# A change to a kernel

A Trainium2 kernel in raw Bass. Each change is traced through the code before it is run; then its result is given, and at the end why.

## The inputs

From the reference program:

~~~python
D_MODEL = 1024
BATCH = 1
SEQ = 512
DEPTH = 1
CHUNK = 64
ROPE_THETA = 10000.0
NORM_EPS = 1e-6
HEAD_DIM = 64
DA_HEADS = 4
DA_V_DIM = 2 * HEAD_DIM
Q_BLOCK = 128
SW_Q_HEADS = 8
SW_KV_HEADS = 2
WINDOW = 128
WINDOW_CHUNKS = WINDOW // CHUNK
DA_Q = DA_HEADS * 2 * HEAD_DIM
DA_K = DA_HEADS * 2 * HEAD_DIM
DA_V = DA_HEADS * DA_V_DIM
SW_Q = SW_Q_HEADS * HEAD_DIM
SW_K = SW_KV_HEADS * HEAD_DIM
SW_V = SW_KV_HEADS * HEAD_DIM
IN_WIDTH = DA_Q + DA_K + DA_V + SW_Q + SW_K + SW_V
DA_WIDTH = DA_V
SW_WIDTH = SW_Q
N_BRANCHES = 2
N_EXPERTS = 64
TOP_K = 8
N_GROUPS = 8
TOPK_GROUPS = 4
EXPERT_FF = 256
SHARED_FF = 256
ROUTED_SCALE = 2.5
MOE_BLOCK = 128
ADA_PARTS = 6
kernel_name = "hybrid_diffattn_swa_sink_moe_adaln"
_drawn_inputs = setup_inputs
def setup_inputs(seed: int = 0) -> dict:
    key = jax.random.key(seed)
    ks = jax.random.split(key, 32)
    f32 = jnp.float32
    def nrm(k, shape, scale):
        return jax.random.normal(k, shape, f32) * scale
    L, D = DEPTH, D_MODEL
    offsets = jax.random.randint(ks[2], (BATCH, 1), 0, 8192, dtype=jnp.int32)
    return {
        'x': nrm(ks[0], (BATCH, SEQ, D), 1.0),
        'c': nrm(ks[1], (BATCH, D), 1.0),
        'positions': offsets + jnp.arange(SEQ, dtype=jnp.int32)[None, :],
        'norm1_g': 1.0 + nrm(ks[3], (L, D), 0.1),
        'norm2_g': 1.0 + nrm(ks[4], (L, D), 0.1),
        'w_ada': nrm(ks[5], (L, D, ADA_PARTS * D), 0.5 * D ** -0.5),
        'b_ada': nrm(ks[6], (L, ADA_PARTS * D), 0.02),
        'w_in': nrm(ks[7], (L, D, IN_WIDTH), D ** -0.5),
        'b_in': nrm(ks[8], (L, IN_WIDTH), 0.02),
        'da_lambda': nrm(ks[9], (L, 4, HEAD_DIM), 0.1),
        'da_norm_g': 1.0 + nrm(ks[10], (L, DA_V_DIM), 0.1),
        'sw_sinks': nrm(ks[11], (L, SW_Q_HEADS), 1.0),
        'w_branch_a': nrm(ks[12], (L, DA_WIDTH, D), DA_WIDTH ** -0.5),
        'w_branch_b': nrm(ks[13], (L, SW_WIDTH, D), SW_WIDTH ** -0.5),
        'w_gate': nrm(ks[14], (L, D, N_BRANCHES * D), D ** -0.5),
        'b_gate': nrm(ks[15], (L, N_BRANCHES * D), 0.02),
        'w_out': nrm(ks[16], (L, D, D), D ** -0.5),
        'w_router': nrm(ks[17], (L, D, N_EXPERTS), D ** -0.5),
        'router_bias': nrm(ks[18], (L, N_EXPERTS), 0.01),
        'w_exp_gate': nrm(ks[19], (L, N_EXPERTS, D, EXPERT_FF), D ** -0.5),
        'w_exp_up': nrm(ks[20], (L, N_EXPERTS, D, EXPERT_FF), D ** -0.5),
        'w_exp_down': nrm(ks[21], (L, N_EXPERTS, EXPERT_FF, D), EXPERT_FF ** -0.5),
        'w_sh_gate': nrm(ks[22], (L, D, SHARED_FF), D ** -0.5),
        'w_sh_up': nrm(ks[23], (L, D, SHARED_FF), D ** -0.5),
        'w_sh_down': nrm(ks[24], (L, SHARED_FF, D), SHARED_FF ** -0.5),
        'final_norm_g': 1.0 + nrm(ks[25], (D,), 0.1),
    }
def setup_inputs(seed=0):
    import zlib
    import numpy as np
    out = dict(_drawn_inputs(seed))
    spreads = {}
    factors = {'b_in': 2.745, 'da_lambda': 5.59, 'sw_sinks': 8.0, 'b_gate': 23.271}
    for name, (base, spread) in spreads.items():
        noise = np.random.default_rng([zlib.crc32(name.encode()), seed]).standard_normal(out[name].shape)
        drawn = base * np.exp(spread * noise) if base else spread * noise
        out[name] = jnp.asarray(drawn.astype(out[name].dtype))
    for name, factor in factors.items():
        out[name] = (out[name] * factor).astype(out[name].dtype)
    return out
~~~

## The kernel

This version passes the check below. Parts that the changes do not touch are left out, as marked.

~~~python
import math
from contextlib import ExitStack
import concourse.bass as bass
from concourse import mybir
ALU = mybir.AluOpType
# ... lines 6 to 11 stand in the diff
D = 1024
S = 512
KD = D // P
TT = S // P
# ... lines 16 to 20 left out
N_EXP = 64
# ... lines 22 to 26 left out
SLOTS = 128
MAX_OVER = 31
ROUTED_SCALE = 2.5
EPS = 1e-6
# ... lines 31 to 36 stand in the diff
TWO_PI_C = 2 * math.pi - TWO_PI_A - TWO_PI_B
ROUND = 1.5 * 2 ** 23
PI_IN = 3.1415925
# ... lines 40 to 44 left out
UNROLL = 8
DEPTH = 4
AHEAD = 5
# ... lines 48 to 66 left out
def psum_tiles():
    tiles = [("ada", u, "D") for u in range(8)]
    tiles += [("qk", j, "A") for j in range(8)]
    tiles += [("v", j, "D") for j in range(4)]
    tiles += [("qk", j, "A") for j in range(8, 13)]
    tiles += [("v", 4, "D"), ("v", 5, "D")]
# ... lines 73 to 79 stand in the diff
          w_sg_d, w_su_d, w_sd_d, fng_d, inv_freq_d, out_d):
    units = weight_units()
    unit_no = {(kind, u): n for n, (kind, u, _, _) in enumerate(units)}
    by_vector = [u for u in range(24) if u not in DIRECT]
    products = [n for n, u in enumerate(units) if u[0] != "ada"]
    def fills(n, s):
        return sum(1 for u in units[:n + 1] if u[2] == s)
    tiles = psum_tiles()
    tile_no = {(k, i): n for n, (k, i, _) in enumerate(tiles)}
# ... lines 89 to 92 left out
    for kind, _, _ in att:
# ... lines 94 to 100 left out
    with ExitStack() as ctx:
        def sb(name, cols, dt=F32):
            return ctx.enter_context(nc.sbuf_tensor(name, [P, cols], dt))
        def sem(name):
            return ctx.enter_context(nc.semaphore(name))
# ... lines 106 to 115 left out
        hT = sb("hT", KD * S)[:, :].rearrange("p (k s) -> p k s", k=KD)
        m_lo, m_hi = map(by_k, same_space(("m_lo", KD * S), ("m_hi", KD * S)))
        G = sb("G", 16 * S)
        O = sb("O", 8 * S)
# ... lines 120 to 148 left out
        y_sb = G[:, TT * D + 2 * D:TT * D + 4 * D].rearrange("p (b d) -> p b d", b=2)
        y_bufs = [y_sb[:, 0, :], y_sb[:, 1, :], xg[:, 0, :], xg[:, 1, :]]
        kdup = xg[:, 0, 0:S]
        o_da = O[:, 0:4 * S].rearrange("p (i h v) -> p i h v", i=TT, h=DA_HEADS)
        o_sw = O[:, 4 * S:8 * S].rearrange("p (i h v) -> p i h v", i=TT, h=SW_HEADS)
        mixed = O[:, 0:2 * S].rearrange("p (b s) -> p b s", b=2)
        junk2 = O[:, 2 * S:4 * S]
        sg = O[:, 2 * S:3 * S]
        which = O[:, 2 * S:6 * S].rearrange("p (i e) -> p i e", i=32)
        TE = TT * N_EXP
        def rt(n, width=TE):
            return O[:, 4 * S + n * TE:4 * S + n * TE + width]
        def te(a):
            return a.rearrange("p (t e) -> p t e", t=TT)
# ... lines 163 to 172 stand in the diff
        tri8 = sb("tri8", 64)
# ... lines 174 to 180 stand in the diff
        lam = gates[:, 7, 0:256]
        at = [0]
        def col(n):
# ... lines 184 to 191 left out
        tok1, dest1 = col(4), col(4)
        denom, rden = col(4), col(4)
        dag = col(1)
# ... lines 195 to 201 stand in the diff
        acc_ready = sem("acc_ready")
        landed = [sem(f"landed{s}") for s in range(12)]
        consts, ident_ready = sem("consts"), sem("ident_ready")
# ... lines 205 to 207 left out
        xn_ready, xT_done, xT_free = sem("xn_ready"), sem("xT_done"), sem("xT_free")
        h_ready, h_hi_ready, h_lo_ready = sem("h_ready"), sem("h_hi_ready"), sem("h_lo_ready")
        w_hi_ready, w_lo_ready = sem("w_hi_ready"), sem("w_lo_ready")
# ... lines 211 to 217 stand in the diff
        s_done, max_ready, exp_done, p_ready = sem("s_done"), sem("max_ready"), sem("exp_done"), sem("p_ready")
        pT_done, pT_ready, pv_done, o_ready = sem("pT_done"), sem("pT_ready"), sem("pv_done"), sem("o_ready")
        sq_done, da_std, da_scaled = sem("sq_done"), sem("da_std"), sem("da_scaled")
        yT_done, y_hi_ready, y_lo_ready = sem("yT_done"), sem("y_hi_ready"), sem("y_lo_ready")
        fng_in = sem("fng_in")
        merged_b, merged = sem("merged_b"), sem("merged")
        x2_ready = sem("x2_ready")
# ... lines 225 to 237 stand in the diff
        y_in = [sem(f"y_in{b}") for b in range(3)]
        x3_ready, rs3_ready, sum_step = sem("x3_ready"), sem("rs3_ready"), sem("sum_step")
# ... lines 240 to 242 left out
        def freed(eng, n):
            if n >= 2:
                owner = tiles[n - 2][2]
                count = sum(1 for t in tiles[:n - 1] if t[2] == owner)
                eng.wait_ge(free_a if owner == "A" else free_d, count)
        def last_tile(kind, u):
            if kind == "in":
                return tile_no["v", 2 * u - 7] if u in (4, 5) else tile_no["v", 5] if u == 8 else tile_no["qk", 2 * u + 1 if u < 4 else 2 * u - 3]
# ... lines 251 to 255 left out
        def slot_left(eng, n, s):
# ... lines 257 to 259 left out
            before = [m for m in range(n) if s in units[m][2:]]
# ... lines 261 to 264 left out
            if kind == "ada" and u in DIRECT:
                eng.wait_ge(tile_done, tile_no["ada", u] + 1)
            elif kind == "ada":
                eng.wait_ge(acc_ready, by_vector.index(u) + 1)
            else:
                eng.wait_ge(tile_done, last_tile(kind, u) + 1)
# ... lines 271 to 279 left out
        def as_k(s, k):
            return slot(s).rearrange("p (k f) -> p k f", k=k)
        @block.sync
        def _(sp):
# ... lines 284 to 288 left out
            src = {
# ... lines 290 to 292 left out
            for n, (kind, u, q, _) in enumerate(units):
# ... lines 294 to 299 left out
                else:
                    w, width = src[kind]
                    dram = w[:, u * width:(u + 1) * width].rearrange("(k p) n -> p k n", p=P)
                sp.dma_start(as_k(q, dram.shape[1]), dram).then_inc(landed[q], 16)
            sp.wait_ge(tile_done, tile_no["branch", 15] + 1)
            for t in range(TT):
                sp.dma_start(x_sb[:, t, :], x_d[t * P:(t + 1) * P, :]).then_inc(x_in[t], 16)
            def load_shared(q, w, k):
                sp.dma_start(as_k(q, k), w.rearrange("(k p) n -> p k n", p=P)).then_inc(landed[q], 16)
            def load_gate_up(e, j):
                q = 3 * (j % DEPTH)
                sp.dma_start(as_k(q, KD), expert_unit(w_eg_d, e)).then_inc(landed[q], 16)
                sp.dma_start(as_k(q + 1, KD), expert_unit(w_eu_d, e)).then_inc(landed[q + 1], 16)
            def load_down(e, j):
                q = 3 * (j % DEPTH) + 2
                sp.dma_start(as_k(q, KF), expert_unit(w_ed_d, e)).then_inc(landed[q], 16)
# ... lines 316 to 318 left out
            sp.wait_ge(tile_done, tile_no["out", 2 * TT - 1] + 1)
# ... lines 320 to 323 left out
            sp.wait_ge(tile_done, tile_no["sh_up", 0] + 1)
# ... lines 325 to 340 left out
            n_over = sp.value_load(over_i[0:1, 32:33], min_val=0, max_val=MAX_OVER)
# ... lines 342 to 366 left out
        def _(pool):
            steps = 0
            def step(ins):
                nonlocal steps
                steps += 1
                ins.then_inc(pool_step, 1)
                pool.wait_ge(pool_step, steps)
# ... lines 374 to 378 left out
            pool.sem_inc(ident_ready, 1)
# ... lines 380 to 403 left out
            for dst, part in ((gate_b, 2), (gate2_b, 5)):
                pool.dma_start(dst[:, :], b_ada_d[part * D:(part + 1) * D].partition_broadcast(P)).then_inc(late_in, 16)
            pool.dma_start(wr, w_router_d.rearrange("(k p) e -> p k e", p=P)).then_inc(late_in, 16)
            def lo_weights(d):
                _, _, q, hi = units[products[d]]
                pool.wait_ge(w_hi_ready, d + 1)
                pool.tensor_tensor(split[q][:, :], slot(q), split[hi][:, :].bitcast(F32), ALU.subtract).then_inc(w_lo_ready, 1)
# ... lines 411 to 413 left out
            for m in range(KD):
# ... lines 415 to 417 left out
                pool.tensor_tensor(m_lo[:, m, :], gates[:, m, :], m_hi[:, m, :].bitcast(F32), ALU.subtract).then_inc(m_lo_ready, 1)
# ... lines 419 to 429 left out
            def gather(e, j):
                pool.wait_ge(idx_ready, e + 1)
# ... lines 432 to 445 left out
            pool.wait_ge(tile_done, tile_no["out", 2 * TT - 1] + 1)
# ... lines 447 to 456 left out
            n_over = pool.value_load(over_i[0:1, 32:33], min_val=0, max_val=MAX_OVER)
# ... lines 458 to 475 left out
            pool.sem_inc(over_done, 1)
        @block.scalar
        def _(act):
# ... lines 479 to 487 left out
            act.activation(rs1, ss1, ACT.Sqrt, bias=eps, scale=1.0 / D).then_inc(std_ready, 1)
# ... lines 489 to 503 left out
            for k in range(KD):
# ... lines 505 to 507 left out
                act.activation(h_hi[:, k, :], hT[:, k, :], ACT.Copy).then_inc(h_hi_ready, 1)
# ... lines 509 to 514 left out
            def empty_qk(j):
# ... lines 516 to 518 left out
                act.wait_ge(tile_done, n + 1)
# ... lines 520 to 553 left out
            def probs_turned(u, n):
# ... lines 555 to 559 left out
                act.activation(pT[:, n % 2, 0:nb * P], bank(T_BANK)[:, 0:nb * P], ACT.Copy).then_inc(pT_ready, 1)
            def gate_tile(j):
                n = tile_no["gate", j]
                act.wait_ge(tile_done, n + 1)
# ... lines 564 to 605 left out
            for t in range(TT):
# ... lines 607 to 611 left out
                act.activation(rs2[:, t:t + 1], ss2[:, t:t + 1], ACT.Sqrt, bias=eps, scale=1.0 / D).then_inc(std_ready, 1)
# ... lines 613 to 621 left out
            act.activation(scores, bank(5)[:, 0:TE], ACT.Sigmoid).then_inc(scores_ready, 1)
            def shared_gate(k):
                n = tile_no["sh_gate", k]
                act.wait_ge(tile_done, n + 1)
                act.activation(sg, bank(n % 2), ACT.Silu).then_inc(free_a, 1)
            shared_gate(0)
            def turn_x(e, b):
                act.wait_ge(xgT_done, e + 1)
                for k in range(KD // 2, KD):
                    ins = act.activation(xgT[:, b, k, :], bank(4, 2)[:, k * P:(k + 1) * P], ACT.Identity,
                                         bias=mod[:, 3 * KD + k:3 * KD + k + 1], scale=a2[:, k:k + 1])
                ins.then_inc(xgT_act, 1)
# ... lines 634 to 637 left out
            def weigh(e, y, w):
                act.wait_ge(dn_done, e + 1)
                act.activation(y[:, 0:S], bank(0), ACT.Copy, scale=w)
                act.activation(y[:, S:D], bank(1), ACT.Copy, scale=w).then_inc(y_ready, 1)
# ... lines 642 to 660 left out
            n_over = act.value_load(over_i[0:1, 32:33], min_val=0, max_val=MAX_OVER)
# ... lines 662 to 676 left out
            for t in range(TT):
# ... lines 678 to 682 left out
                act.activation(rs3[:, t:t + 1], ss3[:, t:t + 1], ACT.Sqrt, bias=eps, scale=1.0 / D).then_inc(std3_ready, 1)
        @block.vector
        def _(dve):
            steps = [0]
            def step(ins):
                ins.then_inc(dve_step, 1)
                steps[0] = steps[0] + 1
            def settle():
                dve.wait_ge(dve_step, steps[0])
# ... lines 692 to 718 left out
            def ada_sum(u):
# ... lines 720 to 724 left out
                if b >= 2:
                    dve.wait_ge(tile_done, tile_no["ada", by_vector[b - 2]] + 1)
                for k in range(KD):
# ... lines 728 to 730 left out
                    else:
                        dve.wait_ge(dve_step, steps[0] - 1)
# ... lines 733 to 735 left out
                dve.tensor_tensor(accs[:, b % 2, 0, :], accs[:, b % 2, 0, :], accs[:, b % 2, 1, :],
                                  ALU.add).then_inc(acc_ready, 1)
            def ada_tile(u):
                n = tile_no["ada", u]
                dve.wait_ge(tile_done, n + 1)
                if u // 4 in (2, 5):
                    g = (gate_b if u // 4 == 2 else gate2_b)[:, u % 4 * 256:(u % 4 + 1) * 256]
                    dve.tensor_tensor(g, g, bank(n % 2)[:, 0:256], ALU.add).then_inc(free_d, 1)
                else:
                    dve.tensor_tensor(mod[:, 2 * u:2 * u + 2], bank(n % 2)[:, 0:2],
                                      cols[:, ROW_ADA + 2 * u:ROW_ADA + 2 * u + 2], ALU.add).then_inc(free_d, 1)
# ... lines 747 to 769 left out
            dve.wait_ge(free_d, 8)
# ... lines 771 to 774 left out
            for k in range(KD + 1):
                if k < KD:
                    dve.tensor_scalar(hT[:, k, :], hT[:, k, :], a1[:, k:k + 1], part(0)[:, k:k + 1],
                                      ALU.mult, ALU.add).then_inc(h_ready, 1)
                if k:
                    dve.wait_ge(h_hi_ready, k)
                    dve.tensor_tensor(h_lo[:, k - 1, :], hT[:, k - 1, :], h_hi[:, k - 1, :].bitcast(F32),
                                      ALU.subtract).then_inc(h_lo_ready, 1)
# ... lines 783 to 789 left out
            dve.tensor_reduce(lam_s, lp, AX_X, ALU.add).then_inc(lam_ready, 1)
# ... lines 791 to 797 left out
            def row_max(u):
# ... lines 799 to 824 left out
                dve.tensor_tensor(pairs(s[:, 12:16]), sink, pairs(s[:, 0:4]), ALU.subtract).then_inc(max_ready, 1)
            def combine(u):
# ... lines 827 to 829 left out
                if kind == "da":
# ... lines 831 to 836 left out
                    dve.scalar_tensor_tensor(out=p0, in0=p0, scalar=s[:, 6:7], in1=p1, op0=ALU.mult,
                                             op1=ALU.add).then_inc(p_ready, 1)
# ... lines 839 to 843 left out
            def out_rows(u):
# ... lines 845 to 847 left out
                if kind == "da":
                    dve.tensor_copy(o_da[:, i, h, :], bank(O_BANK)[:, 0:P]).then_inc(o_ready, 1)
# ... lines 850 to 856 left out
            for kind, j, _ in [t for t in tiles if t[0] in ("qk", "v")]:
                n = tile_no[kind, j]
                if kind == "qk":
                    count = sum(1 for t in tiles[:n + 1] if t[2] == "A")
# ... lines 861 to 864 left out
                    dve.tensor_tensor(qk[:, j, :], qk[:, j, :], swapped[:, j % 2, :], ALU.add).then_inc(roped, 1)
# ... lines 866 to 869 left out
                dve.wait_ge(tile_done, n + 1)
                if j < 4:
                    c, t0 = 256 * (j // 2), 2 * (j % 2)
                    dve.tensor_tensor(v_sb[:, t0:t0 + 2, c:c + 256], bank(n % 2).rearrange("p (t c) -> p t c", t=2),
                                      bias_v[:, c:c + 256].unsqueeze(1).broadcast_to([P, 2, 256]),
                                      ALU.add).then_inc(free_d, 1)
                else:
                    t0 = 2 * (j - 4)
                    dve.tensor_tensor(v_sb[:, t0:t0 + 2, 512:640],
                                      bank(n % 2).rearrange("p (t c) -> p t c", t=2)[:, :, 128:256],
                                      bias_v[:, 512:640].unsqueeze(1).broadcast_to([P, 2, P]),
                                      ALU.add).then_inc(free_d, 1)
# ... lines 882 to 895 left out
            for u in range(NU):
# ... lines 897 to 905 left out
                if u == NU - 1:
# ... lines 907 to 910 left out
                    dve.tensor_tensor(oda, oda, rsq.unsqueeze(2).broadcast_to([P, 16, P]), ALU.mult).then_inc(da_scaled, 1)
                out_rows(u)
            dve.wait_ge(free_d, sum(1 for t in tiles[:tile_no["ada", 23] + 1] if t[2] == "D"))
# ... lines 914 to 924 left out
            for j in range(16):
                n = tile_no["branch", j]
                m, b = j // 2, j % 2
                dve.wait_ge(tile_done, n + 1)
                dve.scalar_tensor_tensor(out=gates[:, 8 * b + m, :], in0=gates[:, 8 * b + m, :], scalar=1.0,
                                         in1=bank(n % 2), op0=ALU.add, op1=ALU.mult).then_inc(free_d, 1)
                if b:
                    count = sum(1 for t in tiles[:n + 1] if t[2] == "D")
                    dve.wait_ge(free_d, count)
                    dve.tensor_tensor(gates[:, m, :], gates[:, m, :], gates[:, 8 + m, :], ALU.add).then_inc(merged, 1)
# ... lines 935 to 942 left out
            def turned2(t):
                dve.wait_ge(xT_done, 2 * TT + 2 * t + 1)
                for k in range(KD // 2):
                    ins = dve.tensor_scalar(hT[:, k, t * P:(t + 1) * P], bank(2)[:, k * P:(k + 1) * P], a2[:, k:k + 1],
                                            part(3)[:, k:k + 1], ALU.mult, ALU.add)
                ins.then_inc(h2_dve, 1)
            for t in range(TT):
                for half in range(2):
                    n = tile_no["out", 2 * t + half]
                    dve.wait_ge(tile_done, n + 1)
                    step(dve.tensor_tensor(mixed[:, half, :], bank(n % 2), gate_b[:, half * S:(half + 1) * S], ALU.mult))
                    settle()
                    dve.sem_inc(free_d, 1)
                    dve.wait_ge(x_in[t], 32)
                    xs = x_sb[:, t, half * S:(half + 1) * S]
                    ins = dve.tensor_tensor(xs, xs, mixed[:, half, :], ALU.add)
                    step(ins) if half == 0 else ins.then_inc(x2_ready, 1)
                    if t and half == 0:
# ... lines 961 to 966 stand in the diff
            for g in range(TT * N_GRP):
                ins = dve.max(top8[:, 8 * g:8 * g + 8], choice[:, 8 * g:8 * g + 8])
            step(ins)
            settle()
            best = top8.rearrange("p (g k) -> p g k", k=8)
            gsc, grank = over_f[:, 0:32], over_f[:, 32:64]
            step(dve.tensor_tensor(gsc.unsqueeze(2), best[:, :, 0:1], best[:, :, 1:2], ALU.add))
# ... lines 974 to 976 left out
            rival = gsc.rearrange("p (t h) -> p t h", t=TT).unsqueeze(2).broadcast_to([P, TT, 8, 8])
            own = gsc.rearrange("p (t g) -> p t g", t=TT).unsqueeze(3).broadcast_to([P, TT, 8, 8])
            dve.tensor_tensor(tgg(masked), rival, own, ALU.is_gt)
            step(dve.tensor_tensor(tgg(replaced), rival, own, ALU.is_equal))
# ... lines 981 to 1001 left out
            for t in range(TT):
                ins = dve.match_replace(te(replaced)[:, t, :], top8[:, 8 * t:8 * t + 8], te(masked)[:, t, :], 2 * MASKED)
            step(ins)
            settle()
            dve.tensor_tensor(chosen, replaced, masked, ALU.not_equal).then_inc(chosen_ready, 1)
            dve.wait_ge(chosen_ready, 1)
            step(dve.tensor_tensor(masked, scores, chosen, ALU.mult))
            for t in range(TT):
                ins = dve.tensor_tensor_scan(te(cum)[:, t, :], ones[:, 0:N_EXP], te(chosen)[:, t, :], 0.0, ALU.mult, ALU.add)
            step(ins)
            settle()
            step(dve.tensor_reduce(denom, te(masked), AX_X, ALU.add))
# ... lines 1014 to 1024 stand in the diff
                m = tile_no["sh_gate", k]
                dve.wait_ge(free_a, sum(1 for t in tiles[:m + 1] if t[2] == "A"))
# ... lines 1027 to 1041 stand in the diff
            slots4 = iota_s[:, :].unsqueeze(1).broadcast_to([P, TT, SLOTS])
            def one_hot(e, b):
                if not isinstance(e, int) or e >= 2:
# ... lines 1045 to 1061 stand in the diff
                    ins = dve.tensor_scalar(xgT[:, b, k, :], bank(4, 2)[:, k * P:(k + 1) * P], a2[:, k:k + 1],
                                            mod[:, 3 * KD + k:3 * KD + k + 1], ALU.mult, ALU.add)
                ins.then_inc(xgT_dve, 1)
            def gate_up(e, b):
                dve.wait_ge(silu_ready, e + 1)
                h = hact[:, b, :, :].rearrange("p k s -> p (k s)")
                dve.tensor_tensor(h, h, bank(2 + b)[:, KF * SLOTS:2 * KF * SLOTS], ALU.mult).then_inc(hact_ready, 1)
            def overflow_list(part):
                if part == 0:
                    step(dve.tensor_scalar(over, counts, float(SLOTS), None, ALU.is_gt))
                    settle()
                    for m in (2, 3):
                        step(dve.scalar_tensor_tensor(out=over, in0=counts, scalar=float(m * SLOTS), in1=over,
                                                      op0=ALU.is_gt, op1=ALU.add))
# ... lines 1076 to 1082 left out
                elif part == 2:
                    step(dve.tensor_reduce(over_f[:, 64:96], which, AX_X, ALU.add))
                    settle()
                    step(dve.tensor_copy(over_i[:, 0:32], over_f[:, 64:96]))
                elif part == 3:
                    step(dve.tensor_tensor(which, which, over.unsqueeze(1).broadcast_to([P, 32, N_EXP]), ALU.mult))
                elif part == 4:
                    step(dve.tensor_reduce(over_f[:, 0:32], which, AX_X, ALU.add))
                    settle()
                    step(dve.tensor_tensor(over_f[:, 0:32], iota_s[:, 0:32], over_f[:, 0:32], ALU.subtract))
                    settle()
                    dve.tensor_scalar(over_f[:, 0:32], over_f[:, 0:32], float(SLOTS), float(SLOTS), ALU.mult,
                                      ALU.add).then_inc(over_list, 1)
            def over_one_hot(i, b):
                e = dve.value_load(over_i[0:1, bass.ds(i, 1)], min_val=0, max_val=N_EXP - 1)
# ... lines 1098 to 1106 stand in the diff
                    if last and j >= UNROLL - 3:
                        for m in (0, 1):
                            at_j = j - (UNROLL - 3) - m
                            if at_j in (0, 1):
                                with dve.If(m < n_over):
                                    if at_j == 0:
# ... lines 1113 to 1119 stand in the diff
                        indices(e + AHEAD, (j + AHEAD) % UNROLL)
                    if not last or j + 1 < UNROLL:
                        gate_up(e + 1, (j + 1) % 2)
                    if not last or j + 2 < UNROLL:
                        dve.wait_ge(gu_done, e + 1)
                        turn_x(e + 2, j % 2)
                    if not last or j + AHEAD + 1 < UNROLL:
                        one_hot(e + AHEAD + 1, (j + AHEAD + 1) % 2)
                    if isinstance(i, int) and i == 0:
                        overflow_list(j)
            turn_x(0, 0)
            turn_x(1, 1)
# ... lines 1132 to 1147 stand in the diff
                    for u in range(DEPTH):
                        i = DEPTH * ii + u
                        with dve.If(i < n_over):
# ... lines 1151 to 1157 stand in the diff
                                turn_x(N_EXP + i + 1, (u + 1) % 2)
            total = O[:, 0:D]
            sums = 0
# ... lines 1161 to 1167 left out
            for t in range(TT):
# ... lines 1169 to 1172 left out
                dve.tensor_reduce(total, rows_k, AX_X, ALU.add).then_inc(summed, 1)
                dve.wait_ge(summed, t + 1)
                for half in range(2):
# ... lines 1176 to 1178 left out
                    dve.tensor_tensor(th, th, bank(4 + n % 4), ALU.add).then_inc(sd_free, 1)
# ... lines 1180 to 1183 left out
                dve.tensor_tensor(x_sb[:, t, :], x_sb[:, t, :], total, ALU.add).then_inc(x3_ready, 1)
# ... lines 1185 to 1188 left out
        def _(pe):
# ... lines 1190 to 1200 left out
            pe.transpose(bank(O_BANK)[:, 0:ROWS], rows[0:ROWS, :], ident[0:ROWS, 0:ROWS]).then_inc(rows_T, 1)
# ... lines 1202 to 1211 left out
            def ada(u):
                n = tile_no["ada", u]
                freed(pe, n)
                if u in DIRECT:
# ... lines 1216 to 1221 left out
                    mm.then_inc(tile_done, 1)
# ... lines 1223 to 1226 left out
                if u // 4 in (2, 5):
                    mm = pe.matmul(bank(n % 2)[:, 0:256], ones[:, :], acc, start=True, stop=True)
                else:
                    for c in range(2):
                        mm = pe.matmul(bank(n % 2)[:, c:c + 1], acc[:, c * P:(c + 1) * P], ones[:, 0:1],
                                       start=True, stop=True)
                mm.then_inc(tile_done, 1)
# ... lines 1234 to 1238 left out
            pe.wait_ge(cact_ready, 1)
            ada(2)
            turn(2, 0)
# ... lines 1242 to 1250 stand in the diff
                if half != 1:
                    freed(pe, n)
                w = [part[:, :].rearrange("p (k f) -> p k f", k=ks) for part in w]
                for k in range(ks) if half is None else range(half * ks // 2, (half + 1) * ks // 2):
                    if n == tile_no["qk", 0]:
                        pe.wait_ge(h_lo_ready, k + 1)
                    mm = three(bank(n % 2), [part[:, k, c * P:(c + 1) * P] for part in w],
                               [part[:, k0 + k, :] for part in x], k == 0, k == ks - 1)
                if half == 0:
                    return
                mm.then_inc(tile_done, 1)
            def h_tile(kind, j, unit, c):
                product_tile(tile_no[kind, j], weights(*unit), c, (h_hi, h_lo), 0, KD)
# ... lines 1264 to 1285 left out
            for u in range(9):
                if u in (4, 5, 8):
# ... lines 1288 to 1292 left out
                    for half in range(2):
# ... lines 1294 to 1301 left out
                        mm.then_inc(tile_done, 1)
# ... lines 1303 to 1342 left out
            pe.wait_ge(free_d, v_count)
# ... lines 1344 to 1360 left out
            for n in range(8):
# ... lines 1362 to 1365 left out
                src = O[:, 4 * S:8 * S] if n < 4 else O[:, 0:4 * S]
# ... lines 1367 to 1393 left out
            for t in range(TT):
                for half in range(2):
# ... lines 1396 to 1405 left out
                    mm.then_inc(tile_done, 1)
# ... lines 1407 to 1412 left out
            pe.wait_ge(logits_ready, TT)
            for t in range(TT):
# ... lines 1415 to 1444 stand in the diff
                tokens(e, e % 2)
            def turn_tokens(e, x):
# ... lines 1447 to 1451 left out
            def gate_up(e, b, q):
                pe.wait_ge(xgT_dve, e + 1)
                pe.wait_ge(xgT_act, e + 1)
                for c in range(2):
                    w = as_k(q + c, KD)
                    for m in range(KF):
                        o = (KF * c + m) * SLOTS
# ... lines 1459 to 1480 left out
            def gate_up_expert(e, i, j):
                arrived(i, j, 0)
                arrived(i, j, 1)
                gate_up(e, j % 2, 3 * (j % DEPTH))
# ... lines 1485 to 1487 left out
            def pe_pass(i, last=False, n_over=None):
                for j in range(UNROLL):
                    e = UNROLL * i + j
                    if last and j >= UNROLL - 2:
                        m = j - UNROLL + 2
                        with pe.If(m < n_over):
                            over_tokens(m, m)
                    if not last or j + AHEAD < UNROLL:
                        tokens(e + AHEAD, (j + AHEAD) % 2)
                    if not last or j + 1 < UNROLL:
                        past(pe, hact_ready, e)
                        gate_up_expert(e + 1, i, j + 1)
                    if not last or j + 2 < UNROLL:
                        turn_expert(e + 2, i, j + 2)
# ... lines 1502 to 1510 stand in the diff
            n_over = pe.value_load(over_i[0:1, 32:33], min_val=0, max_val=MAX_OVER)
            pe_pass(N_EXP // UNROLL - 1, True, n_over)
# ... lines 1513 to 1515 left out
            with pe.If(0 < n_over):
# ... lines 1517 to 1520 left out
            shared_tiles(1, 0)
            pe.wait_ge(hs_ready, KF)
            with pe.Fori(0, OVER_PASSES) as ii:
                with pe.If(DEPTH * ii < n_over):
# ... lines 1525 to 1539 left out
            pe.wait_ge(xgT_dve, n_over + N_EXP)
            pe.wait_ge(xgT_act, n_over + N_EXP)
# ... lines 1542 to 1584 left out
~~~

## The check

Each version is built for the chip and then run in the instruction-level simulator with its race detector on. The run must end, and the outputs must be finite and agree with the reference within bounds. A version can fail by a data race, a semaphore race, a deadlock, NaN or inf, wrong values, a read of memory that it has not written, or a refusal by the build. The simulator fills memory that was never written with NaN and refuses most reads of bytes that still belong to an earlier tile.

## Change 1, to the kernel above

~~~diff
--- before.py
+++ after.py
@@ -6,6 +6,7 @@
 ACT = mybir.ActivationFunctionType
 F32 = mybir.dt.float32
 F32R = mybir.dt.float32r
+BF16 = mybir.dt.bfloat16
 I32 = mybir.dt.int32
 AX_X = mybir.AxisListType.X
 P = 128
@@ -31,6 +32,7 @@
 LAMBDA_INIT = 0.8 - 0.6 * math.exp(-0.3 * 0)
 SCALE = HD ** -0.5
 MASKED = -1e30
+PARTS = 7
 SKIP = 1e6
 TWO_PI_A = 6.28125
 TWO_PI_B = round((2 * math.pi - TWO_PI_A) * 2 ** 20) / 2 ** 20
@@ -73,7 +75,7 @@
     tiles += [(k, u, "A" if k == "gate" else "D") for k, u in gate_tiles()]
     tiles += [("branch", j, "D") for j in range(16)]
     tiles += [("out", j, "D") for j in range(2 * TT)]
-    tiles += [("sh_gate", 0, "A"), ("sh_up", 0, "D"), ("rank", 0, "D"), ("sh_gate", 1, "A"), ("sh_up", 1, "D")]
+    tiles += [("sh_gate", 0, "A"), ("sh_up", 0, "D"), ("sh_gate", 1, "A"), ("sh_up", 1, "D")]
     return tiles
 def build(nc, x_d, c_d, pos_d, n1_d, n2_d, w_ada_d, b_ada_d, w_in_d, b_in_d, lam_d, dag_d, sinks_d,
           w_ba_d, w_bb_d, w_gate_d, b_gate_d, w_out_d, w_router_d, r_bias_d, w_eg_d, w_eu_d, w_ed_d,
@@ -163,10 +165,11 @@
         scores, choice, masked, replaced = rt(0), rt(1), rt(2), rt(3)
         chosen, cum, rank_m = rt(4), rt(5), rt(6)
         logits_T = rt(4, 2 * TE)
-        top8 = O[:, 0:TE]
-        Z = O[:, TE:4 * TE].rearrange("p (t e c) -> p t e c", t=TT, c=3)
-        onehot = sb("onehot", 2 * TT * SLOTS)[:, :].rearrange("p (b t s) -> p b t s", b=2, t=TT)
-        accs = onehot.rearrange("p b t s -> p (b t s)").rearrange("p (b a c) -> p b a c", b=2, a=2)
+        top8 = O[:, 3 * S:3 * S + TE]
+        Z = O[:, 0:TE * PARTS // 2].bitcast(BF16).rearrange("p (t e c) -> p t e c", t=TT, c=PARTS)
+        sums_onehot = sb("sums_onehot", 4 * 256)
+        onehot = sums_onehot[:, 0:TT * SLOTS].bitcast(BF16).rearrange("p (b t s) -> p b t s", b=2, t=TT)
+        accs = sums_onehot[:, :].rearrange("p (b a c) -> p b a c", b=2, a=2)
         iota_s = sb("iota_s", SLOTS)
         upper = sb("upper", P)
         ones = sb("ones", P)
@@ -174,7 +177,7 @@
         rbias = sb("rbias", N_EXP)
         idx_i = ctx.enter_context(nc.sbuf_tensor("idx_i", [P, 2 * UNROLL], I32))
         idx_w = sb("idx_w", UNROLL)
-        idx_f = sb("idx_f", 2 * 3)
+        idx_f = sb("idx_f", 4)
         over_i = ctx.enter_context(nc.sbuf_tensor("over_i", [P, 40], I32))
         over_f = sb("over_f", 3 * 32)
         att_s = sb("att_s", 2 * 24)
@@ -195,7 +198,7 @@
         psum = ctx.enter_context(nc.psum_tensor("psum", [P, 8 * 512], F32))
         def bank(b, n=1):
             return psum[:, b * 512:(b + n) * 512]
-        T_BANK, O_BANK, IDX_BANK = 6, 7, 6
+        T_BANK, O_BANK, IDX_BANK, RANK_BANK = 6, 7, 6, 7
         kdup_ready = sem("kdup_ready")
         x_in = [sem(f"x_in{t}") for t in range(TT)]
         rows_in, pos_in, misc_in, late_in = sem("rows_in"), sem("pos_in"), sem("misc_in"), sem("late_in")
@@ -211,7 +214,7 @@
         m_hi_ready, m_lo_ready = sem("m_hi_ready"), sem("m_lo_ready")
         h2_dve, h2_act = sem("h2_dve"), sem("h2_act")
         logits_done, logits_ready, logits_turned = sem("logits_done"), sem("logits_ready"), sem("logits_turned")
-        scores_ready = sem("scores_ready")
+        scores_ready, rank_done = sem("scores_ready"), sem("rank_done")
         ang_ready, rope_ready = sem("ang_ready"), sem("rope_ready")
         tile_done, free_a, free_d = sem("tile_done"), sem("free_a"), sem("free_d")
         roped, v_ready, lam_ready, lam_exp = sem("roped"), sem("v_ready"), sem("lam_ready"), sem("lam_exp")
@@ -225,13 +228,14 @@
         xn2_stored = [sem(f"xn2_stored{t}") for t in range(2)]
         chosen_ready, routed = sem("chosen_ready"), sem("routed")
         sg_ready, hs_ready = sem("sg_ready"), sem("hs_ready")
-        oh_ready, idx_done, idx_ready = sem("oh_ready"), sem("idx_done"), sem("idx_ready")
+        oh_ready, idx_done, idx_ready, idx_step = sem("oh_ready"), sem("idx_done"), sem("idx_ready"), sem("idx_step")
         gathered = [sem(f"gathered{b}") for b in range(DEPTH)]
         xgT_done, xgT_dve, xgT_act = sem("xgT_done"), sem("xgT_dve"), sem("xgT_act")
         gu_done, dn_done = sem("gu_done"), sem("dn_done")
         silu_ready, hact_ready = sem("silu_ready"), sem("hact_ready")
         y_ready = sem("y_ready")
         scattered = [sem(f"scattered{b}") for b in range(DEPTH)]
+        z_ready = sem("z_ready")
         over_list, over_done = sem("over_list"), sem("over_done")
         ov_landed = [sem(f"ov_landed{q}") for q in range(6)]
         sd_done, sd_free = sem("sd_done"), sem("sd_free")
@@ -961,6 +965,10 @@
                         turned2(t - 1)
                 norm2(t)
             turned2(TT - 1)
+            tok_bc = tok1.unsqueeze(2).broadcast_to([P, TT, N_EXP])
+            dve.tensor_copy(Z[:, :, :, 0], tok_bc).then_inc(z_ready, 1)
+            dve.wait_ge(z_ready, 1)
+            step(dve.tensor_tensor(Z[:, :, :, 2], tok_bc, Z[:, :, :, 0], ALU.subtract))
             dve.wait_ge(scores_ready, 1)
             step(dve.tensor_tensor(te(choice), te(scores), rbias[:, :].unsqueeze(1).broadcast_to([P, TT, N_EXP]), ALU.add))
             settle()
@@ -1014,11 +1022,20 @@
             step(dve.tensor_tensor(cum, cum, chosen, ALU.subtract))
             settle()
             step(dve.reciprocal(rden, denom))
-            step(dve.tensor_copy(Z[:, :, :, 0], tok1.unsqueeze(2).broadcast_to([P, TT, N_EXP])))
-            step(dve.tensor_tensor(Z[:, :, :, 1], te(cum), dest1.unsqueeze(2).broadcast_to([P, TT, N_EXP]), ALU.add))
-            settle()
-            step(dve.scalar_tensor_tensor(out=Z[:, :, :, 2], in0=te(masked), scalar=ROUTED_SCALE,
+            step(dve.tensor_tensor(te(cum), te(cum), dest1.unsqueeze(2).broadcast_to([P, TT, N_EXP]), ALU.add))
+            settle()
+            step(dve.scalar_tensor_tensor(out=te(masked), in0=te(masked), scalar=ROUTED_SCALE,
                                           in1=rden.unsqueeze(2).broadcast_to([P, TT, N_EXP]), op0=ALU.mult, op1=ALU.mult))
+            step(dve.tensor_copy(Z[:, :, :, 1], te(cum)))
+            settle()
+            step(dve.tensor_copy(Z[:, :, :, 4], te(masked)))
+            step(dve.tensor_tensor(Z[:, :, :, 3], te(cum), Z[:, :, :, 1], ALU.subtract))
+            settle()
+            step(dve.tensor_tensor(te(masked), te(masked), Z[:, :, :, 4], ALU.subtract))
+            settle()
+            step(dve.tensor_copy(Z[:, :, :, 5], te(masked)))
+            settle()
+            step(dve.tensor_tensor(Z[:, :, :, 6], te(masked), Z[:, :, :, 5], ALU.subtract))
             def shared_act(k):
                 n = tile_no["sh_up", k]
                 dve.wait_ge(tile_done, n + 1)
@@ -1027,15 +1044,13 @@
                 dve.tensor_tensor(hsT[k], sg, bank(n % 2), ALU.mult).then_inc(hs_ready, 1)
                 dve.wait_ge(hs_ready, k + 1)
                 dve.sem_inc(free_d, 1)
-            shared_act(0)
-            n = tile_no["rank", 0]
-            dve.wait_ge(tile_done, n + 1)
+            dve.wait_ge(rank_done, 1)
             counts, over, cum_o = cum[:, 0:64], cum[:, 64:128], cum[:, 128:192]
-            step(dve.scalar_tensor_tensor(out=rank_m, in0=bank(n % 2)[:, 0:TE], scalar=1.0, in1=chosen, op0=ALU.add, op1=ALU.mult))
-            step(dve.tensor_copy(counts, bank(n % 2)[:, TE:TE + N_EXP]))
-            settle()
-            dve.sem_inc(free_d, 1)
+            step(dve.scalar_tensor_tensor(out=rank_m, in0=bank(RANK_BANK)[:, 0:TE], scalar=1.0, in1=chosen,
+                                          op0=ALU.add, op1=ALU.mult))
+            settle()
             step(dve.tensor_scalar(rank_m, rank_m, 1.0, None, ALU.subtract))
+            step(dve.tensor_copy(counts, bank(RANK_BANK)[:, TE:TE + N_EXP]))
             settle()
             def column(e):
                 return te(rank_m)[:, :, bass.ds(e, 1)].broadcast_to([P, TT, SLOTS])
@@ -1045,17 +1060,20 @@
                     dve.wait_ge(idx_done, e - 1)
                 dve.tensor_tensor(onehot[:, b, :, :], slots4, column(e), ALU.is_equal).then_inc(oh_ready, 1)
             def indices(e, j):
-                v = bank(IDX_BANK)[:, 0:3]
+                v = bank(IDX_BANK)[:, 0:PARTS]
                 dve.wait_ge(idx_done, e + 1)
-                step(dve.tensor_scalar(idx_f[:, 0:2], v[:, 0:2], 0.0, SKIP, ALU.is_equal, ALU.mult))
-                settle()
-                dve.tensor_copy(idx_w[:, j:j + 1], v[:, 2:3])
-                dve.scalar_tensor_tensor(out=idx_i[:, 2 * j:2 * j + 2], in0=v[:, 0:2], scalar=-1.0, in1=idx_f[:, 0:2],
+                dve.tensor_scalar(idx_f[:, 0:2], v[:, 0:2], 0.0, SKIP, ALU.is_equal, ALU.mult).then_inc(idx_step, 1)
+                dve.wait_ge(idx_step, 2 * e + 1)
+                dve.tensor_tensor(idx_f[:, 0:2], idx_f[:, 0:2], v[:, 0:2], ALU.add).then_inc(idx_step, 1)
+                dve.tensor_reduce(idx_w[:, j:j + 1], v[:, 4:7], AX_X, ALU.add)
+                dve.wait_ge(idx_step, 2 * e + 2)
+                dve.scalar_tensor_tensor(out=idx_i[:, 2 * j:2 * j + 2], in0=v[:, 2:4], scalar=-1.0, in1=idx_f[:, 0:2],
                                          op0=ALU.add, op1=ALU.add).then_inc(idx_ready, 1)
             one_hot(0, 0)
             for e in range(AHEAD):
                 one_hot(e + 1, (e + 1) % 2)
                 indices(e, e)
+            shared_act(0)
             def turn_x(e, b):
                 dve.wait_ge(xgT_done, e + 1)
                 for k in range(KD // 2):
@@ -1098,9 +1116,6 @@
                 dve.wait_ge(idx_done, N_EXP - 1 + i)
                 dve.scalar_tensor_tensor(out=onehot[:, b, :, :], in0=slots4, scalar=over_f[:, bass.ds(i, 1)],
                                          in1=column(e), op0=ALU.add, op1=ALU.is_equal).then_inc(oh_ready, 1)
-            def over_indices(i, u, before):
-                steps[0] = i + before
-                indices(N_EXP + i, u)
             def dve_pass(i, last=False, n_over=None):
                 for j in range(UNROLL):
                     e = UNROLL * i + j
@@ -1113,7 +1128,7 @@
                                         over_one_hot(m, m)
                                     else:
                                         dve.wait_ge(scattered[m], 16 * (RINGS - 1))
-                                        over_indices(m, m, all_steps)
+                                        indices(N_EXP + m, m)
                     if not last or j + AHEAD < UNROLL:
                         q = j + AHEAD - UNROLL
                         past(dve, scattered[q % DEPTH], 16 * (UNROLL // DEPTH * i + q // DEPTH + 1))
@@ -1132,16 +1147,10 @@
             gate_up(0, 0)
             passes = N_EXP // UNROLL - 1
             dve_pass(0)
-            before = steps[0] - UNROLL
             with dve.Fori(1, passes) as i:
-                steps[0] = UNROLL * i + before
                 dve_pass(i)
-            steps[0] = before + UNROLL * passes
             n_over = dve.value_load(over_i[0:1, 32:33], min_val=0, max_val=MAX_OVER)
-            all_steps = before + N_EXP - AHEAD
             dve_pass(passes, True, n_over)
-            with dve.If(0 < n_over):
-                turn_x(N_EXP, 0)
             shared_act(1)
             with dve.Fori(0, OVER_PASSES) as ii:
                 with dve.If(DEPTH * ii < n_over):
@@ -1151,7 +1160,7 @@
                             with dve.If(i + 2 < n_over):
                                 over_one_hot(i + 2, u % 2)
                                 dve.wait_ge(scattered[(u + 2) % DEPTH], 16 * (ii + RINGS + (u + 2) // DEPTH))
-                                over_indices(i + 2, (u + 2) % DEPTH, all_steps)
+                                indices(N_EXP + i + 2, (u + 2) % DEPTH)
                             gate_up(N_EXP + i, u % 2)
                             with dve.If(i + 1 < n_over):
                                 dve.wait_ge(gu_done, N_EXP + i)
@@ -1242,9 +1251,11 @@
             turn(3, 0)
             for u in range(3, 8):
                 ada(u)
-            def dense(n, w, c, rhs, ks):
+            def dense(n, w, c, rhs, ks, between=None):
                 freed(pe, n)
                 for k in range(ks):
+                    if between and k == ks // 2:
+                        between()
                     mm = pe.matmul(bank(n % 2), w[:, k, c * P:(c + 1) * P], rhs(k), start=(k == 0), stop=(k == ks - 1))
                 mm.then_inc(tile_done, 1)
             def product_tile(n, w, c, x, k0, ks, half=None):
@@ -1415,30 +1426,29 @@
                 mm = pe.transpose(bank(5)[:, t * N_EXP:(t + 1) * N_EXP], logits_T[0:N_EXP, t * P:(t + 1) * P],
                                   ident[0:N_EXP, 0:N_EXP])
             mm.then_inc(logits_turned, 1)
-            def shared_tiles(k, q):
+            def shared_tiles(k, q, between=None):
                 for c, kind in enumerate(("sh_gate", "sh_up")):
-                    dense(tile_no[kind, k], as_k(q + c, KD), k, lambda k: hT[:, k, :], KD)
+                    dense(tile_no[kind, k], as_k(q + c, KD), k, lambda k: hT[:, k, :], KD, between if c else None)
+            def ranks():
+                def add(lhs, to, src, width, first, last):
+                    return pe.matmul(bank(RANK_BANK)[:, to * N_EXP:(to + width) * N_EXP], lhs[:, :],
+                                     chosen[:, src * N_EXP:(src + width) * N_EXP], start=first, stop=last)
+                pe.wait_ge(chosen_ready, 1)
+                add(upper, 0, 0, TT, True, False)
+                for d in range(1, TT):
+                    add(ones, d, 0, TT - d, False, d == TT - 1)
+                for t in range(TT):
+                    mm = add(ones, TT, t, 1, t == 0, t == TT - 1)
+                mm.then_inc(rank_done, 1)
             for q in (9, 10):
                 pe.wait_ge(landed[q], 16 * (fills(len(units), q) + 1))
-            shared_tiles(0, 9)
-            n = tile_no["rank", 0]
-            freed(pe, n)
-            pe.wait_ge(chosen_ready, 1)
-            def ranks(lhs, to, src, width, first, last):
-                return pe.matmul(bank(n % 2)[:, to * N_EXP:(to + width) * N_EXP], lhs[:, :],
-                                 chosen[:, src * N_EXP:(src + width) * N_EXP], start=first, stop=last)
-            ranks(upper, 0, 0, TT, True, False)
-            for d in range(1, TT):
-                ranks(ones, d, 0, TT - d, False, d == TT - 1)
-            for t in range(TT):
-                mm = ranks(ones, TT, t, 1, t == 0, t == TT - 1)
-            mm.then_inc(tile_done, 1)
+            shared_tiles(0, 9, ranks)
             def tokens(e, b, payload=None):
                 pe.wait_ge(oh_ready, e + 1)
                 past(pe, idx_ready, e)
                 z = Z[:, :, bass.ds(e if payload is None else payload, 1), :]
                 for t in range(TT):
-                    mm = pe.matmul(bank(IDX_BANK)[:, 0:3], onehot[:, b, t, :],
+                    mm = pe.matmul(bank(IDX_BANK)[:, 0:PARTS], onehot[:, b, t, :],
                                    z[:, t, :, :].rearrange("p a c -> p (a c)"), start=(t == 0), stop=(t == TT - 1))
                 mm.then_inc(idx_done, 1)
             for e in range(AHEAD):
@@ -1502,9 +1512,9 @@
                     arrived(i, j, 2)
                     down(e, j % 2, 3 * (j % DEPTH) + 2)
             turn_expert(0, 0, 0)
+            gate_up_expert(0, 0, 0)
             turn_expert(1, 0, 1)
-            gate_up_expert(0, 0, 0)
-            pe.wait_ge(free_d, sum(1 for t in tiles[:tile_no["rank", 0] + 1] if t[2] == "D"))
+            pe.wait_ge(hs_ready, 1)
             pe_pass(0)
             with pe.Fori(1, N_EXP // UNROLL - 1) as i:
                 pe_pass(i)
~~~

### Trace

1. The diff, hunk by hunk.
- Names: `BF16`, `PARTS = 7`. Tiles: `("rank", 0, "D")` leaves the list.
- Buffers: `top8` to `O[3*S:3*S+TE]`; `Z` bf16 with 7 columns at `O[0:TE*PARTS//2]`; `sums_onehot` of 1024 words holds `accs` and a bf16 `onehot`; `idx_f` shrinks to 4. `RANK_BANK = 7`.
- Semaphores: `rank_done`, `idx_step`, `z_ready` are added.
- Vector: Z columns 0 and 2 are made early, the others as bf16 parts later; ranks come from bank 7; `indices` uses `idx_step`; `shared_act(0)` moves behind the first indices; `over_indices` and the step bookkeeping go; `If(0 < n_over): turn_x(N_EXP, 0)` goes; the overflow loop calls `indices` directly.
- PE: `dense` takes `between`; `ranks()` runs inside tile `sh_up 0`; payload width is `PARTS`; `gate_up_expert(0, 0, 0)` precedes `turn_expert(1, 0, 1)`; `wait_ge(hs_ready, 1)` replaces a `free_d` wait.

2. Memory of the new layout. S = 512, TE = 4*64 = 256. Z takes 256*7/2 = 896 words, O[0:896]. `top8` is O[1536:1792], `sg` is O[1024:1536], `rt(0)` starts at O[2048]. Nothing live overlaps. `mixed` is O[0:1024], and Z column 0 is now written right after `turned2(TT - 1)`. Is `mixed` still being read? Its last reader is the Vector add that increments `x2_ready`, earlier on the same queue, and `turned2` waits on transposes of the normalised rows that follow from it. `junk2` covers O[1024:2048]; `top8` is written after `scores_ready`, which follows the norms. `onehot` needs 2*4*128 = 1024 bf16 = 512 words, inside 1024; `accs` needs 2*2*256 = 1024. These close. The wait that makes `tok1` ready is left out.

3. Z's values. Column 0 is a bf16 copy of `tok1`, ordered by `z_ready` before column 2 takes the remainder. Columns 1 and 3 do the same for `cum + dest1`; 4, 5 and 6 split the weight in three. Is each read behind a settle? `te(cum)` is settled before column 1 is copied, column 1 before column 3, column 4 before `masked` is reduced, column 5 before column 6. The last Z write is stepped, and the settle after `rank_m` covers it before any `oh_ready`. The matmul takes bf16 on both operands and writes fp32 to PSUM, as the Trainium skill's PSUM page requires of TensorE. This holds.

4. `indices`. For e = 0 the waits are `idx_step` 1 and 2; for e = 4, 9 and 10; for e = 63, 127 and 128. Each call adds two increments, both on Vector, so the totals match when calls run in order of e. An empty slot has v[0] = v[1] = 0 and gets SKIP; a filled slot gets high + low - 1. `idx_f[:, 0:2]` fits in 4 columns. `idx_w` is written by the `tensor_reduce` ahead of the instruction that increments `idx_ready`; ScalarE/VectorE queues are strict FIFO in the skill. The PSUM input is one tensor in each instruction (`v[:, 2:4]` beside SBUF `idx_f`). Legal.

5. Rank in bank 7. `ranks()` runs at k = 4 of `sh_up 0` and waits for `chosen_ready`. Could that cycle? `chosen` comes from Vector, which no longer has `shared_act(0)` in front of its reads, and the scores precede the shared tiles on ACT. The tile's open group is in bank 0 or 1, so the `start=True` in bank 7 leaves its bits alone. Inside bank 7 the count group starts after the rank group's last matmul, on disjoint columns. Vector waits on `rank_done` before reading. Closed.

6. Reordered start. `shared_act(0)` waits on `sh_up 0`, which PE finishes before its first `tokens`. PE then turns expert 0, waits in `gate_up` for `xgT_dve >= 1`, and turns expert 1. Vector issues `turn_x(0, 0)`, `turn_x(1, 1)`, `gate_up(0, 0)`. Vector's `turn_x(0, 0)` needs only the first transpose. ACT's corresponding order is left out. `hs_ready >= 1` follows the multiply that reads the `sh_up 0` bank, and `sg_ready` stands before that; the replaced wait loses no reader there.

7. The removed step counting. `dve_pass(0)` still uses `step` in `overflow_list`, with compile-time counts. In the Fori body no `step` remains, since `indices` now uses `idx_step`, so discarding `steps[0] = ...` leaves the count consistent.

8. The removed `turn_x(N_EXP, 0)`. Does another line issue it? The calls of `turn_x` on Vector: `turn_x(0, 0)`, `turn_x(1, 1)`; in `dve_pass`, `turn_x(e + 2, j % 2)` under `if not last or j + 2 < UNROLL`. In the last pass i = 7, j runs to 5, so the largest is e + 2 = 61 + 2 = 63. That is 64 increments of `xgT_dve`. In the overflow loop the only call is `turn_x(N_EXP + i + 1, (u + 1) % 2)` under `If(i + 1 < n_over)`, which starts at 65 for i = 0. `turn_x(64, 0)` is issued nowhere; the whole span around the last pass and the loop is printed.

9. Who needs it? Take n_over = 1. PE's `gate_up(e, ...)` begins `pe.wait_ge(xgT_dve, e + 1)`; for overflow expert 64 this is 65, while Vector stops at 64. Vector's loop at i = 0 calls `gate_up(N_EXP + i, u % 2)`, which waits `silu_ready >= 65`; that follows PE's gate/up matmul, which has not run. Vector waits on ACT, ACT on PE, PE on Vector. Independently of PE's left-out overflow body, the printed `pe.wait_ge(xgT_dve, n_over + N_EXP)` demands 65 and gets 64. With n_over = 3 the calls supply at most 64 + 2 = 66 against 67, and i = 0 blocks first because `turn_x(65, 1)` sits behind `gate_up(64, 0)`.

10. Is n_over zero with these inputs? It counts extra lists for experts holding more than `SLOTS = 128` tokens. The mean load is 512*8/64 = 64. All tokens share the shift, `part(3)`: `w_ada` at 0.5*D^-0.5 and silu of a unit normal (rms about 0.6) give about 0.3 per feature, so each expert's logit has a shared offset of about 0.3, against a per-token spread of about 1.05. Choosing 12.5 % puts the threshold near 1.15*1.1 = 1.26; a share of 25 % needs an offset near 1.26 - 0.67*1.05 = 0.55, or 1.8 sigma, about 3.5 % of 64 experts, so around two. Group selection changes this only roughly. n_over >= 1 is very likely; it is an estimate, not a certainty.

11. Weighing. The bf16 split, the rank bank and the index semaphores all close. The one fault is the missing transposed copy for the first overflow expert: with any overflow, `xgT_dve` ends one short and PE, ACT and Vector wait for one another. Only a draw with no overflow at all escapes it. The forecast is a hang.

Verdict before the run: it deadlocks (chance of passing: 6 in 100).

### Result

The version deadlocked.

~~~text
DeadlockException: Deadlock detected!
simulate(): machine quiescent with 7 timeline(s) still parked — deadlock:
  Core 0: DVE waits for ACT, ACT waits for PE, PE waits for DVE.
  The program has branches, so an instruction said to be still to come may never run.
  Core 0: DVE is stuck at I-3975 (TensorTensor, kernel.py:1086): silu_ready (Sem195) is 64 and must be >= 65. ACT I-1856 (Activation, kernel.py:640) would add 1, but ACT is stuck at it; 3 more instructions would add to it.
  Core 0: ACT is stuck at I-1856 (Activation, kernel.py:640): gu_done (Sem193) is 64 and must be >= 65. PE I-8499 (Matmult, kernel.py:1470) would add 1, but comes 32 instructions after I-8467, where PE is stuck; 3 more instructions would add to it.
  Core 0: PE is stuck at I-8467 (EventSemaphore, just before kernel.py:1470): xgT_dve (Sem191) is 64 and must be >= 65. DVE I-3989 (TensorScalarPtr, kernel.py:1080) would add 1, but comes 8 instructions after I-3975, where DVE is stuck; 3 more instructions would add to it.
  Core 0: PL is stuck at I-779 (RegisterAlu, just before kernel.py:446): y_ready (Sem197) is 64 and must be >= 65. ACT I-1880 (Activation, kernel.py:645) would add 1, but comes 13 instructions after I-1856, where ACT is stuck; 3 more instructions would add to it.
  Core 0: SP is stuck at I-9032 (FusedRegOps, just before kernel.py:354): dn_done (Sem194) is 64 and must be >= 65. PE I-8529 (Matmult, kernel.py:1479) would add 1, but comes 51 instructions after I-8467, where PE is stuck; 3 more instructions would add to it.
~~~

## Trying a fix

Steps 8 and 9 found this fault: the change removed `turn_x(N_EXP, 0)`, so DVE parks in `gate_up(64, 0)` on `silu_ready` 64 of 65, ACT on `gu_done` 64 of 65, and PE on `xgT_dve` 64 of 65. The repair restores that one guarded call before `shared_act(1)`.

~~~diff
--- before.py
+++ after.py
@@ -1152,4 +1152,6 @@
             n_over = dve.value_load(over_i[0:1, 32:33], min_val=0, max_val=MAX_OVER)
             dve_pass(passes, True, n_over)
+            with dve.If(0 < n_over):
+                turn_x(N_EXP, 0)
             shared_act(1)
             with dve.Fori(0, OVER_PASSES) as ii:
~~~

With the call back, `xgT_dve` reaches 65 before the loop, and the loop's calls bring it to `n_over + N_EXP`. PE's first overflow transposes precede `shared_tiles(1, 0)` as before, so the call adds no cycle. The run got through 64 experts before it stopped, which supports the new start order and `idx_step`. What stays open is wrong values or a race in the overflow part, which has not yet run. Chance of passing: 88 in 100.

The patched version passed the check.

The pass confirms that the missing turn was the fault; the patched version was not run on a chip. The patch cures it and gives up only the removal of that call. The forecast's "the overflow part, which has not yet run" is too wide: DVE had already issued `over_one_hot(0, 0)` and `indices(N_EXP, 0)` in the last pass. That PE's first overflow transposes come before `shared_tiles(1, 0)` rests on left-out lines.

## Why change 1 failed

The rule comes from the code and the message: an increment queued behind a wait that depends on it never comes. Before the change, the guarded call ahead of the overflow loop turned its first expert, so each trip had only the next one to turn. On a chip the same waits could not be met; the Trainium skill on debugging hangs names unsatisfiable semaphore waits as a cause of hangs.

The trace in hindsight. One detail is false: step 6 says that `sg_ready` stands before the multiply, but the printed `shared_act` waits there on `free_a`, which ACT's `shared_gate` increments; step 6's conclusion about the replaced wait does not change. Step 8 decided the case, and step 9 gave the cycle that the message prints. Step 10 was an estimate that some expert overflows; the result settles it, since PE, ACT and DVE all reached expert 64. Step 2 left the readiness of `tok1` open, and step 6 left ACT's order open, both on left-out lines. The patched version keeps both parts as they are, so its pass shows no fault there in the simulator. Step 9 did not need PE's left-out overflow body; the message confirms that PE waits there as the step assumed.

To carry over. When a change removes a prologue call ahead of a software-pipelined loop that prepares item i + 1 on trip i, check who still prepares the loop's first item, and count its semaphore against the first consumer's wait for inputs that enter the loop.
